# Input-projection chunk order (value projection moved to the end) and the waits and logits banks at the start of attention

A Trainium2 kernel in raw Bass, reviewed for correctness before it was run.

## The reference

~~~python
import math
import jax, jax.numpy as jnp
from jax import lax
import numpy as np
D_MODEL = 1024
BATCH = 1
SEQ = 512
DEPTH = 1
HGRN_HEADS = 4
HGRN_DK = 128
HGRN_DV = 128
HGRN_WIDTH = HGRN_HEADS * HGRN_DV
HGRN_CHUNK = 64
ATT_HEADS = 8
ATT_DH = 64
ATT_WIDTH = ATT_HEADS * ATT_DH
IDX_HEADS = 8
IDX_DIM = 64
TOPK_MAX = 256
Q_BLOCK = 128
N_BUCKETS = 32
MAX_DISTANCE = 128
MIX_WIDTH = HGRN_WIDTH + ATT_WIDTH
FFN_HIDDEN = -(-8 * D_MODEL // (3 * 256)) * 256
EPS = 1e-6
PROJ_SIZES = (HGRN_HEADS * HGRN_DK,
              HGRN_HEADS * HGRN_DK,
              HGRN_WIDTH,
              HGRN_WIDTH,
              ATT_WIDTH,
              ATT_WIDTH,
              ATT_WIDTH,
              IDX_HEADS * IDX_DIM,
              IDX_DIM,
              IDX_HEADS)
PROJ_TOTAL = sum(PROJ_SIZES)
PROJ_SPLITS = tuple(int(v) for v in np.cumsum(PROJ_SIZES)[:-1])
kernel_name = "hymba_hgrn2_dsa_sandwich_block"
def rmsnorm(x, gain):
    xf = x.astype(jnp.float32)
    xf = xf * lax.rsqrt(jnp.mean(xf * xf, axis=-1, keepdims=True) + EPS)
    return (xf * gain.astype(jnp.float32)).astype(x.dtype)
def hgrn2_mixer(q, f_logit, i, g, lb, gnorm):
    B, S, _ = q.shape
    C = HGRN_CHUNK
    nc = S // C
    f32 = jnp.float32
    qf = jax.nn.silu(q.astype(f32))
    f = lb + (1.0 - lb) * jax.nn.sigmoid(f_logit.astype(f32))
    log_f = jnp.log(f)
    kf = 1.0 - f
    vf = i.astype(f32)
    def to_chunks(t, d):
        return t.reshape(B, nc, C, HGRN_HEADS, d).transpose(1, 0, 3, 2, 4)
    xs = (to_chunks(qf, HGRN_DK), to_chunks(kf, HGRN_DK),
          to_chunks(vf, HGRN_DV), to_chunks(log_f, HGRN_DK))
    causal = jnp.tril(jnp.ones((C, C), dtype=bool))[None, None, :, :, None]
    def step(state, chunk):
        qb, kb, vb, gb = chunk
        b = jnp.cumsum(gb, axis=2)
        diff = b[:, :, :, None, :] - b[:, :, None, :, :]
        decay = jnp.exp(jnp.where(causal, diff, -jnp.inf))
        scores = jnp.einsum('bhtk,bhtsk,bhsk->bhts', qb, decay, kb)
        o = (jnp.einsum('bhts,bhsv->bhtv', scores, vb)
             + jnp.einsum('bhtk,bhkv->bhtv', qb * jnp.exp(b), state))
        b_last = b[:, :, -1:, :]
        new_state = (jnp.exp(b_last[:, :, 0, :])[..., None] * state
                     + jnp.einsum('bhsk,bhsv->bhkv', kb * jnp.exp(b_last - b), vb))
        return new_state, o
    s0 = jnp.zeros((B, HGRN_HEADS, HGRN_DK, HGRN_DV), f32)
    _, o = lax.scan(step, s0, xs)
    o = o.transpose(1, 0, 3, 2, 4).reshape(B, S, HGRN_HEADS, HGRN_DV)
    o = rmsnorm(o, gnorm).reshape(B, S, HGRN_WIDTH)
    return (o * jax.nn.silu(g.astype(f32))).astype(q.dtype)
def t5_bucket(n):
    n = jnp.maximum(n, 0)
    max_exact = N_BUCKETS // 2
    nf = jnp.maximum(n, 1).astype(jnp.float32)
    large = max_exact + (jnp.log(nf / max_exact) / math.log(MAX_DISTANCE / max_exact)
                         * (N_BUCKETS - max_exact)).astype(jnp.int32)
    large = jnp.minimum(large, N_BUCKETS - 1)
    return jnp.where(n < max_exact, n, large)
def dsa_mixer(q, k, v, q_idx, k_idx, w_idx, rel_bias):
    B, S = q.shape[0], q.shape[1]
    top = min(TOPK_MAX, S // 4)
    nb = S // Q_BLOCK
    f32 = jnp.float32
    scale = ATT_DH ** -0.5
    k_idx32 = k_idx.astype(f32) * (IDX_DIM ** -0.5)
    w32 = w_idx.astype(f32) * (IDX_HEADS ** -0.5)
    bias_tab = rel_bias.astype(f32)
    key_pos = jnp.arange(S, dtype=jnp.int32)
    gather = jax.vmap(lambda src, idx: src[idx])
    def blocks(t):
        return t.reshape((B, nb, Q_BLOCK) + t.shape[2:]).swapaxes(0, 1)
    def one_block(xs):
        qb, qib, wb, blk = xs
        qpos = blk * Q_BLOCK + jnp.arange(Q_BLOCK, dtype=jnp.int32)
        causal = key_pos[None, :] <= qpos[:, None]
        dots = jnp.einsum('bqhd,bsd->bqhs', qib.astype(f32), k_idx32)
        score = jnp.einsum('bqh,bqhs->bqs', wb, jax.nn.relu(dots))
        score = jnp.where(causal[None], score, -jnp.inf)
        _, sel = lax.top_k(score, top)
        k_sel = gather(k, sel)
        v_sel = gather(v, sel)
        dist = qpos[None, :, None] - sel
        bias = bias_tab[t5_bucket(dist)]
        logits = (jnp.einsum('bqhd,bqkhd->bqhk', qb, k_sel).astype(f32) * scale
                  + bias.transpose(0, 1, 3, 2))
        logits = jnp.where((dist >= 0)[:, :, None, :], logits, -jnp.inf)
        p = jax.nn.softmax(logits, axis=-1)
        return jnp.einsum('bqhk,bqkhd->bqhd', p.astype(v.dtype), v_sel)
    out = lax.map(one_block, (blocks(q), blocks(q_idx), blocks(w32),
                              jnp.arange(nb, dtype=jnp.int32)))
    return out.swapaxes(0, 1).reshape(B, S, ATT_WIDTH)
def setup_inputs(seed: int = 0) -> dict:
    key = jax.random.key(seed)
    ks = jax.random.split(key, 14)
    f32 = jnp.float32
    n = lambda k, shape, s: jax.random.normal(k, shape, f32) * s
    return {
        "x": n(ks[0], (BATCH, SEQ, D_MODEL), 1.0),
        "w_in": n(ks[1], (DEPTH, D_MODEL, PROJ_TOTAL), D_MODEL ** -0.5),
        "lb_logits": n(ks[2], (DEPTH + 1, HGRN_HEADS * HGRN_DK), 0.5),
        "hgrn_gnorm": 1.0 + n(ks[3], (DEPTH, HGRN_DV), 0.1),
        "rel_bias": n(ks[4], (N_BUCKETS, ATT_HEADS), 0.5),
        "w_o": n(ks[5], (DEPTH, MIX_WIDTH, D_MODEL), MIX_WIDTH ** -0.5),
        "norm_pre_mix": 1.0 + n(ks[6], (DEPTH, D_MODEL), 0.1),
        "norm_post_mix": 1.0 + n(ks[7], (DEPTH, D_MODEL), 0.1),
        "norm_pre_ffn": 1.0 + n(ks[8], (DEPTH, D_MODEL), 0.1),
        "norm_post_ffn": 1.0 + n(ks[9], (DEPTH, D_MODEL), 0.1),
        "w_gate": n(ks[10], (DEPTH, D_MODEL, FFN_HIDDEN), D_MODEL ** -0.5),
        "w_up": n(ks[11], (DEPTH, D_MODEL, FFN_HIDDEN), D_MODEL ** -0.5),
        "w_down": n(ks[12], (DEPTH, FFN_HIDDEN, D_MODEL), FFN_HIDDEN ** -0.5),
    }
def reference(x, w_in, lb_logits, hgrn_gnorm, rel_bias, w_o, norm_pre_mix, norm_post_mix,
              norm_pre_ffn, norm_post_ffn, w_gate, w_up, w_down):
    B, S, _ = x.shape
    lb_all = jnp.cumsum(jax.nn.softmax(lb_logits.astype(jnp.float32), axis=0), axis=0)
    for l in range(DEPTH):
        h = rmsnorm(x, norm_pre_mix[l])
        proj = jnp.einsum('bsd,de->bse', h, w_in[l])
        hq, hf, hi, hg, aq, ak, av, iq, ik, iw = jnp.split(proj, PROJ_SPLITS, axis=-1)
        y_a = hgrn2_mixer(hq, hf, hi, hg, lb_all[l], hgrn_gnorm[l])
        y_b = dsa_mixer(aq.reshape(B, S, ATT_HEADS, ATT_DH),
                        ak.reshape(B, S, ATT_HEADS, ATT_DH),
                        av.reshape(B, S, ATT_HEADS, ATT_DH),
                        iq.reshape(B, S, IDX_HEADS, IDX_DIM), ik, iw, rel_bias)
        y = jnp.einsum('bse,ed->bsd', jnp.concatenate([y_a, y_b.astype(y_a.dtype)], axis=-1), w_o[l])
        x = x + rmsnorm(y, norm_post_mix[l])
        h = rmsnorm(x, norm_pre_ffn[l])
        ff = jax.nn.silu(jnp.einsum('bsd,df->bsf', h, w_gate[l])) * jnp.einsum('bsd,df->bsf', h, w_up[l])
        ff = jnp.einsum('bsf,fd->bsd', ff, w_down[l])
        x = x + rmsnorm(ff, norm_post_ffn[l])
    return x
_drawn_inputs = setup_inputs
def setup_inputs(seed=0):
    import zlib
    import numpy as np
    out = dict(_drawn_inputs(seed))
    spreads = {}
    factors = {}
    for name, (base, spread) in spreads.items():
        noise = np.random.default_rng([zlib.crc32(name.encode()), seed]).standard_normal(out[name].shape)
        drawn = base * np.exp(spread * noise) if base else spread * noise
        out[name] = __import__('jax').numpy.asarray(drawn.astype(out[name].dtype))
    for name, factor in factors.items():
        out[name] = (out[name] * factor).astype(out[name].dtype)
    return out
~~~

## The kernel before

This version passed the check below.

Parts that the change does not touch are left out, as marked.

~~~python
from contextlib import ExitStack
import numpy as np
import concourse.bass as bass
from concourse import mybir
P = 128
F32 = mybir.dt.float32
F32R = mybir.dt.float32r
U32 = mybir.dt.uint32
ALU = mybir.AluOpType
ACT = mybir.ActivationFunctionType
HEADS_A, DK = 4, 128
HEADS_B, DH = 8, 64
TOPK_MAX = 256
N_BUCKETS, MAX_DISTANCE = 32, 128
EPS = 1e-6
FUTURE = -2.0e38
TAKEN = -3.0e38
CLOSED = -1.0e30
def bucket_onehot(seq):
    exact = N_BUCKETS // 2
    n = np.maximum(seq - 1 - np.arange(seq + P), 0)
    large = exact + (np.log(np.maximum(n, 1) / exact) / np.log(MAX_DISTANCE / exact)
                     * (N_BUCKETS - exact) + 1e-9).astype(np.int64)
    bucket = np.where(n < exact, n, np.minimum(large, N_BUCKETS - 1))
    return (np.arange(N_BUCKETS)[:, None] == bucket[None, :]).astype(np.float32)
def hymba_layer(nc, x, w_in, lb_logits, hgrn_gnorm, rel_bias, w_o, norm_pre_mix, norm_post_mix,
                norm_pre_ffn, norm_post_ffn, w_gate, w_up, w_down, onehot, out):
    _, S, D = x.shape
    F = w_gate.shape[2]
    TB = S // P
    KT = D // P
    FT = F // P
    W = HEADS_A * DK
    TOP = min(TOPK_MAX, S // 4)
    assert (S, D, W, TB, KT, FT, TOP) == (512, 1024, 512, 4, 8, 22, 128)
    CH = KT * 256
    x_d, out_d = x[0], out[0]
    wi, wo, wg, wu, wd = w_in[0], w_o[0], w_gate[0], w_up[0], w_down[0]
    NEAR = 2 * P
    grow = nc.dram_tensor("bias_row", [HEADS_B, S + P], F32, kind="Internal").ap()
    vscr = nc.dram_tensor("odd_v_rows", [TB // 2, P, W], F32, kind="Internal").ap()
    vmir = nc.dram_tensor("odd_v_rows_mirror", [TB // 2, P, W], F32, kind="Internal").ap()
    gscr = nc.dram_tensor("bias_by_distance", [HEADS_B, P, NEAR + P], F32, kind="Internal").ap()
    SEG = {"f": W, "q": 0, "i": 2 * W, "g": 3 * W, "aq": 4 * W, "ak": 5 * W, "av": 6 * W, "iq": 7 * W}
    chunks = [("iq", 0), ("iq", 1), ("ikw", 0)]
    chunks += [(s, c) for s in ("f", "q", "i", "av", "g", "aq", "ak") for c in range(2)]
    J_WO = len(chunks)
    chunks += [("wo", c) for c in range(KT // 2)]
    J_FF = len(chunks)
    for c in range(FT // 2):
        chunks += [("gate", c), ("up", c)]
    J_DN = len(chunks)
    chunks += [("down", c) for c in range(FT // 2)]
    NCH = len(chunks)
    IKW = DH + HEADS_B
    groups = []
    for j in range(J_WO):
        for m in range(1 if chunks[j][0] == "ikw" else 2):
            groups.append((j, chunks[j][0], chunks[j][1], m))
    first_group = {}
    for g, (j, kind, c, m) in enumerate(groups):
        first_group.setdefault(kind, g)
    LEVELS = [64, 32, 16, 8, 4, 2, 1]
    G_L0 = first_group["i"] + 1
    LEVEL_AT = {G_L0 + l: l for l in range(len(LEVELS))}
    G_DIAG = G_L0 + len(LEVELS)
    G_ENDS, G_OFF, G_REC, G_YNORM, G_YTURN, G_YGATE = (G_DIAG + n for n in (1, 2, 3, 5, 9, 10))
    PAIRS = [(c, s) for c in range(TB) for s in range(c)]
    G_TOPK = first_group["f"] + 2
    UNITS = TB * HEADS_B
    DOTS = (TB - 1) * HEADS_B
    TURN_LAG, PV_LAG = 3, 5
    TURN_BANK = (4, 6, 2, 4)
    with ExitStack() as ctx:
        def sb(name, shape, dt=F32):
            return ctx.enter_context(nc.sbuf_tensor(name, shape, dt))
        def sem(name):
            return ctx.enter_context(nc.semaphore(name))
        PS = ctx.enter_context(nc.psum_tensor("PS", [P, 8, 512], F32))
        hT_hi = sb("hT_hi", [P, KT, S], F32R)
        hT_lo = sb("hT_lo", [P, KT, S], F32R)
        raw = sb("raw", [P, 2, CH])
        w_hi = sb("w_hi", [P, 2, CH], F32R)
        w_lo = sb("w_lo", [P, 2, CH], F32R)
        ident = sb("ident", [P, P])
        lmask = sb("lmask", [P, len(LEVELS), 2, 64])
        mirror = sb("mirror", [P, P])
        M0 = sb("M0", [P, P])
        iw = sb("iw", [P, TB, HEADS_B])
        ss = sb("ss", [P, 40])
        ms = sb("ms", [P, 40])
        rstd = sb("rstd", [P, 40])
        mhalf = sb("mhalf", [P, 16])
        lbt = sb("lbt", [P, 2, HEADS_A])
        lbw = sb("lbw", [P, 6, HEADS_A])
        gn = sb("gn", [P, 1])
        eB = sb("eB", [P, HEADS_A, TB])
        top8 = sb("top8", [P, 8])
        far = sb("far", [P, HEADS_B])
        mx = sb("mx", [P, UNITS])
        nm = sb("nm", [P, UNITS])
        sm = sb("sm", [P, UNITS])
        rs = sb("rs", [P, UNITS])
        N1, N2 = FT * 2 * S, 7936
        low = ExitStack()
        A1 = low.enter_context(nc.sbuf_tensor("A1", [P, N1], F32))
        low.close()
        with ExitStack() as low:
            low.enter_context(nc.sbuf_tensor("A1_front", [P, 6144], F32))
            QK = low.enter_context(nc.sbuf_tensor("QK", [P, 3, HEADS_B, S], F32R))
        with ExitStack() as low:
            low.enter_context(nc.sbuf_tensor("A1_most", [P, 18432], F32))
            w_x = low.enter_context(nc.sbuf_tensor("w_x", [P, 2, CH], F32R))
        ff = sb("ff", [P, FT, 2, S], F32R)
        A2 = sb("A2", [P, N2])
        def a1(o, n):
            return A1[:, o:o + n]
        QS, QX, KS = QK[:, 0], QK[:, 1], QK[:, 2]
        gT, ya, av = a1(0, 2048), a1(2048, 2048), a1(4096, 2048)
        gain_in, iwT = a1(4096, 1024), a1(5120, 512)
        V = a1(6144, 2048)
        Z = [a1(8192, 2048), a1(10240, 2048)]
        Vn = a1(19456, 1024).rearrange("p (m n) -> p m n", m=2)
        K1 = a1(20480, 1024)
        Sd = a1(12288, 2048).rearrange("p (c n) -> p c n", c=TB)
        So = a1(14336, 3072).rearrange("p (i n) -> p i n", i=len(PAIRS))
        UX, LX = a1(17408, 512), a1(17920, 512)
        xin = a1(18432, 4096).rearrange("p (t d) -> p t d", t=TB)
        rl = [a1(18432, 512), a1(18944, 512)]
        BM = [a1(18432, 512), a1(18944, 512), a1(3072, 512)]
        QK_BANK = (0, 1, 7)
        Pb = [a1(19456 + 512 * i, 512) for i in range(4)]
        PT = [a1(21504 + 512 * i, 512) for i in range(2)]
        yb = [a1(2048, 512), a1(2560, 512)]
        scr = [a1(6144 + 1024 * i, 1024) for i in range(TB)]
        qT, kT = A2[:, 0:2048], A2[:, 2048:4096]
        x2 = A2[:, 0:4096].rearrange("p (t d) -> p t d", t=TB)
        bT = A2[:, 4096:6144]
        oh_sb, tab, g_sb = A2[0:N_BUCKETS, 4096:4736], A2[0:N_BUCKETS, 4736:4744], A2[0:HEADS_B, 4768:5408]
        gain_mid = A2[:, 4096:6144].rearrange("p (a d) -> p a d", a=2)
        sig = [A2[:, 4096:4608], A2[:, 4608:5120]]
        fraw = [A2[:, 5120:5632], A2[:, 5632:6144]]
        SC = {1: A2[:, 6144:6400], 2: A2[:, 6400:6784], 3: A2[:, 6784:7296]}
        gain_out = A2[:, 6144:7168]
        raw_ikw = A2[:, 7296:7296 + KT * IKW]
        Bh = A2[:, 0:4096].rearrange("p (h c) -> p h c", h=HEADS_B)
        junk = a1(18432, 1024)
        junk_mid = a1(10240, 1024)
        s_x = [sem(f"x_landed{t}") for t in range(TB)]
        s_gin = sem("gain_in_landed")
        s_small = sem("small_landed")
        s_raw = [sem(f"raw_landed{i}") for i in range(2)]
        s_ikw = sem("ikw_raw_landed")
        s_hi = sem("w_hi_ready")
        s_lo = sem("w_lo_ready")
        STACKED = [g for g in range(len(groups)) if groups[g][1] in ("iq", "ikw", "aq", "ak")]
        s_rows = sem("row_chunk_used")
        s_ss = sem("sumsq_ready")
        s_rs = sem("rstd_ready")
        s_pool = sem("pool_chain")
        s_dve = sem("dve_chain")
        s_const = sem("const_ready")
        s_hx = sem("h_ready")
        s_hps = sem("hT_psum")
        s_hhi = sem("hT_hi_ready")
        s_hlo = sem("hT_lo_ready")
        s_proj = sem("proj_done")
        s_ev = [sem(f"proj_evacuated{b}") for b in range(4)]
        s_sig = sem("silu_sigmoid_ready")
        s_lbm = sem("lb_max_sub")
        s_lbe = sem("lb_exp")
        s_gps = sem("bias_row_psum")
        s_gsb = sem("bias_row_sbuf")
        s_grow = sem("bias_row_stored")
        s_gst = sem("bias_rows_spread")
        s_far = sem("far_bias_landed")
        s_bh = sem("bias_tile_landed")
        s_bfar = sem("far_bias_spread")
        s_sth = sem("stack_hi_ready")
        s_iwp = sem("w_idx_psum")
        s_iws = sem("w_idx_ready")
        s_dot = sem("idx_dots")
        s_rl = sem("idx_relu")
        s_sc = sem("idx_score")
        s_fut = sem("score_causal")
        s_mask = sem("mask_ready")
        s_f = sem("forget_ready")
        s_ln = sem("log_f_ready")
        s_b = sem("cumsum_ready")
        s_rst = sem("scan_reset_ready")
        s_D = sem("level_exponent")
        s_E = sem("level_exp")
        s_Z = sem("level_operands")
        s_lvl = sem("level_scores_psum")
        s_ma = sem("level_merged")
        s_vs = sem("odd_v_rows_stored")
        s_vm = sem("odd_v_rows_mirrored")
        s_vr = sem("odd_v_rows_landed")
        s_eb = sem("chunk_decay")
        s_off = sem("offdiag_psum")
        s_ofs = sem("offdiag_sbuf")
        s_o = sem("hgrn_o_psum")
        s_half = sem("half_of_squares")
        s_ya = sem("hgrn_o_sbuf")
        s_yn = sem("hgrn_y_normed")
        s_yt = sem("hgrn_yT_psum")
        s_yg = sem("hgrn_yT_gated")
        s_bm = sem("bias_mask")
        s_qk = sem("logits_psum")
        s_nm = sem("neg_max")
        s_ex = sem("exp_done")
        s_ptp = sem("probsT_psum")
        s_pts = [sem("probsT_sbuf_even"), sem("probsT_sbuf_odd")]
        s_pv = sem("pv_done")
        s_yb = sem("attention_y_normed")
        s_ybt = sem("attention_yT_psum")
# ... lines 217 to 235 left out
        def indexer_beside(g):
            n = (g - first_group["f"]) * KT - 6
            return range(min(max(n, 0), DOTS), min(max(n + KT, 0), DOTS))
        def level_bank(l, p):
            return 4 + 2 * (l % 2) + p
        def last_of_chunk(g):
            return g + 1 == len(groups) or groups[g + 1][0] != groups[g][0]
        def evacuated(eng, g):
            eng.wait_ge(s_ev[g % 4], g // 4 + 1)
        NORMS = [("in", t) for t in range(TB)] + [("hgrn", 0)]
# ... lines 246 to 256 left out
        def used(eng, j):
            if j < J_WO:
                eng.wait_ge(s_proj, sum(g[0] <= j for g in groups))
            elif j < J_FF:
                eng.wait_ge(*((s_wo, TB) if j >= J_FF - 2 else (s_rows, j - J_WO + 1)))
# ... lines 262 to 265 left out
        def raw_src(j):
            kind, c = chunks[j]
            if kind == "ikw":
                return wi[:, 8 * W:8 * W + IKW].rearrange("(k p) n -> p k n", p=P)
# ... lines 270 to 275 left out
        J_IKW = 2
# ... lines 277 to 287 left out
        W_SLOT = {J_FF - 1: 2, J_FF: 0, J_FF + 1: 1, J_FF + 2: 2}
# ... lines 289 to 300 left out
        def view(t, j):
            kind = chunks[j][0]
            if kind == "ikw":
                return t[:, 0:KT * IKW].rearrange("p (k n) -> p k n", k=KT)
# ... lines 305 to 339 left out
        def _(pool):
# ... lines 341 to 381 left out
            for l, z in enumerate(LEVELS):
# ... lines 383 to 395 left out
                if l == 3:
                    for e in range(2):
                        k5 = chunks_of(kT, e).rearrange("p m (n u z) -> p m n u z", u=2, z=1)[:, :, :, e, :]
                        pool.tensor_copy(rows_of(K1, 1, e), k5)
            pool.wait_ge(s_lvl, 2 * len(LEVELS))
            for e in range(2):
                b3 = in_row_order(bT, e)
# ... lines 403 to 405 left out
            pool.wait_ge(s_gst, 16)
            pool.wait_ge(s_lvl, 2 * len(LEVELS) + TB)
            pool.wait_ge(s_Z, len(LEVELS) + 2)
            for h in range(HEADS_B):
                pool.dma_start(Bh[:, h, S - NEAR:S], bass.AP(tensor=gscr.tensor, offset=h * P * (NEAR + P) + P - 1,
                                                             ap=[[NEAR + P - 1, P], [1, NEAR]])).then_inc(s_bh, 16)
            pool.wait_ge(s_far, 16)
            pool.tensor_copy(Bh[:, :, 0:S - NEAR], far[:, :].unsqueeze(2).to_broadcast([P, HEADS_B, S - NEAR])
                             ).then_inc(s_bfar, 1)
            pool.wait_ge(s_E, len(LEVELS) + 2)
            pool.wait_ge(s_eb, 1)
            for a, gain in enumerate((norm_post_mix, norm_pre_ffn)):
# ... lines 418 to 425 left out
            for u in range(UNITS):
# ... lines 427 to 434 left out
                M = M0[:, :] if b == 0 else SC[b]
# ... lines 436 to 449 left out
        def _(act):
# ... lines 451 to 481 left out
            def evac(g):
                j, kind, c, m = groups[g]
                act.wait_ge(s_proj, g + 1)
                ps = PS[:, g % 4, :]
                done = s_ev[g % 4]
                h = 2 * c + m
                if kind in ("iq", "aq"):
                    if kind == "aq":
                        act.wait_ge(s_o, TB)
                    for e in range(2):
                        scale = DH ** -0.5 if kind == "aq" else 1.0
                        act.activation(QS[0:DH, 2 * h + e, :], ps[e * DH:(e + 1) * DH, :], ACT.Copy, scale=scale)
                        o = act.activation(QX[DH:P, 2 * h + e, :], ps[e * DH:(e + 1) * DH, :], ACT.Copy, scale=scale)
                    o.then_inc(s_sth, 1)
                elif kind == "ak":
                    for e in range(2):
                        o = act.activation(KS[0:DH, 2 * h + e, :], ps[e * DH:(e + 1) * DH, :], ACT.Copy)
# ... lines 499 to 503 left out
                elif kind == "f":
                    if g == first_group["f"]:
                        act.wait_ge(s_grow, 16)
                    act.activation(hb(kT, h), ps, ACT.Sigmoid).then_inc(done, 1)
                elif kind in ("q", "g"):
                    act.activation(hb(qT if kind == "q" else gT, h), ps, ACT.Sigmoid).then_inc(s_sig, 1)
                elif kind == "i":
# ... lines 511 to 513 left out
                    if (c, m) == (1, 1):
                        for i in range(4):
                            evacuated(act, first_group["i"] + i)
                        act.dma_start(vscr.rearrange("m p n -> p m n"), Vn).then_inc(s_vs, 16)
                else:
# ... lines 519 to 521 left out
                    elif (c, m) == (0, 1):
                        act.wait_ge(s_vm, 16)
                        act.dma_start(V.rearrange("p (m e n) -> p m e n", e=2, n=W)[:, :, 1, :],
                                      vmir.rearrange("m p n -> p m n")).then_inc(s_vr, 16)
                    act.activation(av.rearrange("p (t n) -> p t n", t=TB)[:, 2 * m:2 * m + 2, c * 256:(c + 1) * 256],
                                   ps.rearrange("p (t n) -> p t n", t=2), ACT.Copy).then_inc(done, 1)
            def level_exp(l):
                act.wait_ge(s_D, l + 1)
                D = Z[l % 2] if LEVELS[l] > 1 else late(l)
                act.activation(D, D, ACT.Exp).then_inc(s_E, 1)
            for g, (j, kind, c, m) in enumerate(groups):
                if g in LEVEL_AT:
                    level_exp(LEVEL_AT[g])
# ... lines 535 to 541 left out
                if last_of_chunk(g) and j + 2 <= J_WO:
                    split(j + 2)
                if g == first_group["q"] - 1:
                    act.wait_ge(s_f, 1)
                    act.activation(Z[0], bT, ACT.Ln).then_inc(s_ln, 1)
                if g == G_DIAG:
                    b4 = bT.rearrange("p (h c t) -> p h c t", h=HEADS_A, c=TB)
                    act.activation(eB[:, :, :], b4[:, :, :, P - 1], ACT.Exp).then_inc(s_eb, 1)
                    act.wait_ge(s_lvl, 2 * (len(LEVELS) - 1))
                    act.activation(Z[1], bT, ACT.Exp).then_inc(s_E, 1)
                    act.wait_ge(s_D, len(LEVELS) + 1)
                    act.activation(Z[0], Z[0], ACT.Exp).then_inc(s_E, 1)
                if g == G_OFF:
                    for i in range(len(PAIRS)):
                        act.wait_ge(s_off, i + 1)
                        act.activation(So[:, i, :], PS[:, 4 + i % 4, :], ACT.Copy).then_inc(s_ofs, 1)
# ... lines 558 to 566 left out
            def y_hi_a(h):
                if h == 0:
                    act.wait_ge(s_yg, TB)
                    used(act, J_WO - 1)
                act.activation(hT_hi[:, h, :], hb(gT, h), ACT.Copy).then_inc(s_yhi, 1)
# ... lines 572 to 635 left out
        def _(dve):
# ... lines 637 to 670 left out
            def silu_mul(g):
                j, kind, c, m = groups[g]
                n_sig = g - first_group["q"] if kind == "q" else g - first_group["g"] + 4
                dve.wait_ge(s_sig, n_sig + 1)
                dst = hb(qT if kind == "q" else gT, 2 * c + m)
# ... lines 676 to 702 left out
            def chunk_ends():
                dve.wait_ge(s_E, len(LEVELS) + 1)
                link(dve.tensor_tensor(Z[1], Z[1], qT, ALU.mult))
                dve.wait_ge(s_E, len(LEVELS) + 2)
                link(dve.tensor_tensor(Z[0], Z[0], kT, ALU.mult))
                dve.wait_ge(s_eb, 1)
# ... lines 709 to 714 left out
            def diagonal():
                dve.wait_ge(s_ma, 2 * len(LEVELS))
                for c in range(TB):
                    dve.wait_ge(s_lvl, 2 * len(LEVELS) + c + 1)
                    own = (ident, mirror)[c % 2]
                    dve.copy_predicated(Sd[:, c, :].rearrange("p (h t) -> p h t", t=P),
                                        own[:, :].bitcast(U32).unsqueeze(1).to_broadcast([P, HEADS_A, P]),
                                        PS[:, 4 + c, :].rearrange("p (h t) -> p h t", t=P)).then_inc(s_ma, 1)
            def y_gate():
                for h in range(HEADS_A):
                    evacuated(dve, first_group["g"] + h)
                for t in range(TB):
                    dve.wait_ge(s_yt, t + 1)
                    v = gT.rearrange("p (h t) -> p h t", t=S)[:, :, t * P:(t + 1) * P]
                    dve.scalar_tensor_tensor(out=v, in0=PS[:, 4 + t, :].rearrange("p (h t) -> p h t", t=P),
                                             scalar=gn[:, 0:1], in1=v, op0=ALU.mult, op1=ALU.mult).then_inc(s_yg, 1)
            def stack_lo(g):
                j, kind, c, m = groups[g]
                dve.wait_ge(s_sth, STACKED.index(g) + 1)
                ps = PS[:, g % 4, :]
                h = 2 * c + m
                scale = DH ** -0.5 if kind == "aq" else 1.0
                for e in range(1 if kind == "ikw" else 2):
                    p, i = ps[e * DH:(e + 1) * DH, :], 0 if kind == "ikw" else 2 * h + e
                    if kind in ("iq", "aq"):
                        hi = (QX[DH:P, i, :] if e else QS[0:DH, i, :]).bitcast(F32)
                        outs = (QS[DH:P, i, :], QX[0:DH, i, :])
# ... lines 742 to 747 left out
            def evac(g):
                if g in STACKED:
                    stack_lo(g)
                elif groups[g][1] in ("q", "g"):
                    silu_mul(g)
            def level_operands(l):
                z = LEVELS[l]
                dve.wait_ge(s_E, l + 1)
                if l == 0:
                    for h in range(HEADS_A):
                        evacuated(dve, first_group["q"] + h)
                u3 = late(l).rearrange("p (n z) -> p n z", z=z)
                o = dve.tensor_tensor(u3, u3, upper(qT, z)[:, :, 1, :], ALU.mult)
# ... lines 761 to 764 left out
                o.then_inc(s_Z, 1)
            for g, (j, kind, _, m) in enumerate(groups):
                if g in LEVEL_AT:
                    level_operands(LEVEL_AT[g])
# ... lines 769 to 789 left out
                if g >= G_TOPK:
                    topk_rounds(2 if g < G_L0 - 4 or g > G_REC else 1)
                if g == first_group["q"] - 1:
                    for h in range(HEADS_A):
                        evacuated(dve, first_group["f"] + h)
                        o = dve.tensor_scalar(hb(bT, h), hb(kT, h), lbw[:, 5, h:h + 1], lbw[:, 4, h:h + 1],
                                              ALU.mult, ALU.add)
# ... lines 797 to 799 left out
                    o.then_inc(s_f, 1)
                elif g == first_group["q"] + 1:
                    dve.wait_ge(s_ln, 1)
                    dve.wait_ge(s_rst, 1)
# ... lines 804 to 837 left out
            for i in range(UNITS + PV_LAG):
                if i < UNITS:
# ... lines 840 to 842 left out
                    if i >= 4:
                        dve.wait_ge(s_ptp, i - 3)
                    link(dve.tensor_tensor_reduce(Pb[i % 4][:, 0:n], PS[:, QK_BANK[i % 3], 0:n], BM[i % 3][:, 0:n], 1.0,
                                                  -3.4e38, ALU.add, ALU.max, mx[:, i:i + 1]))
                    dve.tensor_scalar(nm[:, i:i + 1], mx[:, i:i + 1], -1.0, None, ALU.mult).then_inc(s_nm, 1)
# ... lines 848 to 920 left out
        def _(pe):
# ... lines 922 to 934 left out
            def project(g):
                j, kind, _, m = groups[g]
                pe.wait_ge(s_lo, j + 1)
                w = w_split(j)
                if g >= 4:
                    evacuated(pe, g - 4)
                if kind in ("i", "av"):
                    for tt in range(2):
                        t = 2 * m + tt
# ... lines 944 to 948 left out
                else:
                    feature_group(w, m, IKW if kind == "ikw" else P, g % 4, 0, S, s_proj,
                                  (lambda k: indexer_dot(g, k)) if len(indexer_beside(g)) else None)
            def turn(src, bank):
                for k in range(KT):
# ... lines 954 to 959 left out
            def indexer_dot(g, k):
                u = (g - first_group["f"]) * KT + k - 6
                if u == 0:
                    evacuated(pe, first_group["ikw"])
                    for t in range(TB):
                        o = pe.transpose(PS[:, 6, t * HEADS_B:(t + 1) * HEADS_B], iwT[DH:IKW, t * P:(t + 1) * P],
# ... lines 966 to 969 left out
                    if u >= 2:
                        pe.wait_ge(s_rl, u - 1)
                    stacked_dots(PS[:, 4 + u % 2, 0:(b + 1) * P], b, h, 0).then_inc(s_dot, 1)
            def level(l):
                pe.wait_ge(s_Z, l + 1)
                if l == 1:
                    pe.wait_ge(s_iws, 1)
                for p in range(TB // 2):
                    if l >= 2:
                        pe.wait_ge(s_ma, 2 * (l - 2) + p + 1)
                    for h in range(HEADS_A):
                        m = h * (TB // 2) + p
                        a = early(l)[:, m * P:(m + 1) * P] if LEVELS[l] > 1 else K1[:, m * P:(m + 1) * P]
                        o = pe.matmul(PS[:, level_bank(l, p), h * P:(h + 1) * P], a, late(l)[:, m * P:(m + 1) * P],
                                      start=True, stop=True)
                    o.then_inc(s_lvl, 1)
            def diagonals():
                for c in range(TB):
                    if c < 2:
                        pe.wait_ge(s_ma, 2 * (len(LEVELS) - 1) + c + 1)
                    for h in range(HEADS_A):
                        o = pe.matmul(PS[:, 4 + c, h * P:(h + 1) * P], hb(kT, h)[:, c * P:(c + 1) * P],
                                      hb(qT, h)[:, c * P:(c + 1) * P], start=True, stop=True)
                    o.then_inc(s_lvl, 1)
            def between_chunks():
                pe.wait_ge(s_Z, len(LEVELS) + 2)
                for i, (c, s) in enumerate(PAIRS):
                    if i < 4:
                        pe.wait_ge(s_ma, 2 * len(LEVELS) + i + 1)
                    else:
                        pe.wait_ge(s_ofs, i - 3)
                    for h in range(HEADS_A):
                        q = UX[:, h * P:(h + 1) * P] if c == 3 and s < 2 else hb(Z[1], h)[:, c * P:(c + 1) * P]
                        k = LX[:, h * P:(h + 1) * P] if c > 1 and s == 0 else hb(Z[0], h)[:, s * P:(s + 1) * P]
                        o = pe.matmul(PS[:, 4 + i % 4, h * P:(h + 1) * P], k, q, start=True, stop=True)
                    o.then_inc(s_off, 1)
            def recurrence_out():
                pe.wait_ge(s_ofs, len(PAIRS))
                pe.wait_ge(s_ma, 2 * len(LEVELS) + TB)
                for g in range(4):
                    evacuated(pe, first_group["i"] + g)
                pe.wait_ge(s_vr, 16)
                for c in range(TB):
                    for h in range(HEADS_A):
                        for s in range(c + 1):
                            S_t = Sd[:, c, :] if s == c else So[:, PAIRS.index((c, s)), :]
                            o = pe.matmul(PS[:, 4 + c, h * P:(h + 1) * P], S_t[:, h * P:(h + 1) * P],
                                          V[:, s * W + h * DK:s * W + (h + 1) * DK], start=(s == 0), stop=(s == c))
                    o.then_inc(s_o, 1)
            def turn_y():
                pe.wait_ge(s_yn, 1)
                for t in range(TB):
                    for h in range(HEADS_A):
                        o = pe.transpose(PS[:, 4 + t, h * P:(h + 1) * P],
                                         ya[:, t * W + h * DK:t * W + (h + 1) * DK], ident[:, :])
                    o.then_inc(s_yt, 1)
            pe.wait_ge(s_small, 64)
            pe.matmul(PS[0:HEADS_B, 0, :], tab, oh_sb[:, 0:S], start=True, stop=True)
            pe.matmul(PS[0:HEADS_B, 1, 0:P], tab, oh_sb[:, S:S + P], start=True, stop=True).then_inc(s_gps, 1)
            pe.wait_ge(s_const, 1)
            for t in range(TB):
                pe.wait_ge(s_hx, t + 1)
                if t == 3:
                    pe.wait_ge(s_hlo, 1)
                turn(xin[:, t, :], TURN_BANK[t])
            pe.wait_ge(s_gsb, 1)
            pe.wait_ge(s_lo, 1)
            pe.wait_ge(s_hlo, 2)
            for m in range(2):
                feature_group(w_split(0), m, P, m, 0, S // 2, None)
            pe.wait_ge(s_hlo, TB)
            for m in range(2):
                feature_group(w_split(0), m, P, m, S // 2, S, s_proj)
            for g in range(2, len(groups)):
                project(g)
                if g in LEVEL_AT:
                    level(LEVEL_AT[g])
                elif g == G_DIAG:
                    diagonals()
                elif g == G_OFF:
                    between_chunks()
                elif g == G_REC:
                    recurrence_out()
                elif g == G_YTURN:
                    turn_y()
            for g in range(first_group["av"], len(groups)):
                evacuated(pe, g)
            def turn_y_b(b):
                pe.wait_ge(s_yb, b + 1)
                if b >= 1:
                    pe.wait_ge(s_ylo, HEADS_A + b)
                for k in range(4):
                    o = pe.transpose(PS[:, 6, k * P:(k + 1) * P], yb[b % 2][:, k * P:(k + 1) * P], ident[:, :])
                o.then_inc(s_ybt, 1)
            for i in range(UNITS + PV_LAG):
                if i < UNITS:
                    b, h = divmod(i, HEADS_B)
                    if i == 2:
                        pe.wait_ge(s_yg, TB)
                    if i >= 3:
                        pe.wait_ge(s_nm, i - 2)
                    stacked_dots(PS[:, QK_BANK[i % 3], 0:(b + 1) * P], b, h, h).then_inc(s_qk, 1)
                if i >= PV_LAG:
                    u = i - PV_LAG
                    b, h = divmod(u, HEADS_B)
                    pe.wait_ge(s_pts[u % 2], u // 2 + 1)
                    if u == 0:
                        pe.wait_ge(s_yg, TB)
                    if h == 0 and b >= 2:
                        pe.wait_ge(s_yb, b - 1)
                    for s in range(b + 1):
                        o = pe.matmul(PS[:, 4 + b % 2, h * DH:(h + 1) * DH], PT[u % 2][:, s * P:(s + 1) * P],
                                      av[:, s * W + h * DH:s * W + (h + 1) * DH], start=(s == 0), stop=(s == b))
                    o.then_inc(s_pv, 1)
                if TURN_LAG <= i < UNITS + TURN_LAG:
                    u = i - TURN_LAG
                    pe.wait_ge(s_ex, u + 1)
                    if u >= 2:
                        pe.wait_ge(s_pts[u % 2], u // 2)
                    for s in range(u // HEADS_B + 1):
                        o = pe.transpose(PS[:, 2 + u % 2, s * P:(s + 1) * P], Pb[u % 4][:, s * P:(s + 1) * P],
                                         ident[:, :])
                    o.then_inc(s_ptp, 1)
                b = block_done(i - 2)
                if b is not None:
                    turn_y_b(b)
            def row_block(j, k0, acts, t, first, last):
                w = w_split(j)
                for kk in range(2):
                    k = k0 + kk
                    for half in range(2):
                        o = passes(k, [x[:, t * P:(t + 1) * P] for x in acts(k)],
                                   [x[:, kk, half * 512:(half + 1) * 512] for x in w],
                                   PS[:, 2 * t + half, :], first and kk == 0, last and kk == 1)
                return o
            pe.wait_ge(s_ylo, HEADS_A)
            def y_parts(k):
                return hT_hi[:, k, :], hT_lo[:, k, :]
            for c in range(KT // 2 - 2):
                pe.wait_ge(s_lo, J_WO + c + 1)
                for t in range(TB):
                    if c == 0 and t == 0:
                        pe.wait_ge(s_nm, UNITS)
                    elif c == 0 and t == 1:
                        pe.wait_ge(s_pts[0], UNITS // 2)
                        pe.wait_ge(s_pts[1], UNITS // 2)
                    elif c == 0 and t == 2:
                        turn_y_b(TB - 1)
                    elif c == 0 and t == 3:
                        pe.wait_ge(s_ylo, HEADS_A + TB)
                    o = row_block(J_WO + c, 2 * c, y_parts, t, c == 0, False)
                o.then_inc(s_rows, 1)
            pe.wait_ge(s_lo, J_FF)
            for t in range(TB):
                for c in (KT // 2 - 2, KT // 2 - 1):
                    if t == 3 and c == KT // 2 - 1:
                        pe.wait_ge(s_hx, TB + 2)
                        turn(scr[1], 2)
                    o = row_block(J_WO + c, 2 * c, y_parts, t, False, c == KT // 2 - 1)
                o.then_inc(s_wo, 1)
                if t == 2:
                    pe.wait_ge(s_hx, TB + 1)
                    turn(scr[0], 0)
            pe.wait_ge(s_hlo, TB + 2)
            pe.wait_ge(s_lo, J_FF + 1)
            for m in range(2):
                feature_group(w_split(J_FF), m, P, m, 0, S // 2, None)
            pe.wait_ge(s_hx, TB + 3)
            turn(scr[2], 4)
            pe.wait_ge(s_lo, J_FF + 2)
            for m in range(2):
                if m == 1:
                    pe.wait_ge(s_hx, TB + 4)
                    turn(scr[3], 6)
                feature_group(w_split(J_FF + 1), m, P, 2 + m, 0, S // 2, None)
            pe.wait_ge(s_hlo, 2 * TB)
            for j in range(J_FF, J_DN):
                c, up = divmod(j - J_FF, 2)
                pe.wait_ge(s_lo, j + 1)
                for m in range(2):
                    if c >= 1:
                        pe.wait_ge(s_fr, 2 * (c - 1) + m + 1)
                    feature_group(w_split(j), m, P, 2 * up + m, S // 2 if c == 0 else 0, S, s_gu)
            for c in range(FT // 2):
                pe.wait_ge(s_lo, J_DN + c + 1)
                pe.wait_ge(s_flo, 2 * c + 2)
                last = c == FT // 2 - 1
                for t in (2, 3, 0, 1) if c == 0 else range(TB):
                    if c == 0 and t == 0:
                        pe.wait_ge(s_fr, FT)
                    o = row_block(J_DN + c, 2 * c, lambda k: (ff[:, k, 0, :], ff[:, k, 1, :]), t, c == 0, last)
                    if last:
                        o.then_inc(s_dn, 1)
                if not last:
                    o.then_inc(s_rows, 1)
    return nc
_INS = ['x', 'w_in', 'lb_logits', 'hgrn_gnorm', 'rel_bias', 'w_o', 'norm_pre_mix', 'norm_post_mix',
        'norm_pre_ffn', 'norm_post_ffn', 'w_gate', 'w_up', 'w_down']
_OUTS = [((1, 512, 1024), 'float32')]
def kernel(**inputs):
    import numpy as _np
    import concourse.bacc as _bacc
# ... lines 1172 to 1175 left out
    for name in _INS:
        a = _np.ascontiguousarray(inputs[name])
        arrays[f"in_{name}_dram"] = a
        args.append(nc.dram_tensor(f"in_{name}_dram", a.shape, _mybir.dt.from_np(a.dtype), kind="ExternalInput").ap())
    onehot = bucket_onehot(inputs["x"].shape[1])
    arrays["onehot_dram"] = onehot
    args.append(nc.dram_tensor("onehot_dram", onehot.shape, _mybir.dt.from_np(onehot.dtype),
                               kind="ExternalInput").ap())
    for i, (shape, dtype) in enumerate(_OUTS):
        dt = _mybir.dt.from_np(_np.dtype(dtype))
        args.append(nc.dram_tensor(f"out_{i}_dram", shape, dt, kind="ExternalOutput").ap())
    hymba_layer(nc, *args)
    r = _run(nc, [arrays], core_ids=[0])
    got = tuple(r.results[0][f"out_{i}_dram"] for i in range(len(_OUTS)))
    return got[0]
~~~

## The change

The attention value projection moves from the middle of the input-projection stream to its end, after the gate, query and key chunks. The attention loop needs `av` only at its first probabilities-times-values matmul, so the first logits can start while the last `av` groups are still being evacuated. The single wait on all late groups is split into one wait per PSUM bank, placed just before that bank's first use. `QK_BANK` is reversed, so that bank 0, which the last `av` group uses, comes last.

~~~diff
--- before.py
+++ after.py
@@ -42,9 +42,9 @@
     vmir = nc.dram_tensor("odd_v_rows_mirror", [TB // 2, P, W], F32, kind="Internal").ap()
     gscr = nc.dram_tensor("bias_by_distance", [HEADS_B, P, NEAR + P], F32, kind="Internal").ap()
     SEG = {"f": W, "q": 0, "i": 2 * W, "g": 3 * W, "aq": 4 * W, "ak": 5 * W, "av": 6 * W, "iq": 7 * W}
     chunks = [("iq", 0), ("iq", 1), ("ikw", 0)]
-    chunks += [(s, c) for s in ("f", "q", "i", "av", "g", "aq", "ak") for c in range(2)]
+    chunks += [(s, c) for s in ("f", "q", "i", "g", "aq", "ak", "av") for c in range(2)]
     J_WO = len(chunks)
     chunks += [("wo", c) for c in range(KT // 2)]
     J_FF = len(chunks)
     for c in range(FT // 2):
@@ -127,9 +127,9 @@
         UX, LX = a1(17408, 512), a1(17920, 512)
         xin = a1(18432, 4096).rearrange("p (t d) -> p t d", t=TB)
         rl = [a1(18432, 512), a1(18944, 512)]
         BM = [a1(18432, 512), a1(18944, 512), a1(3072, 512)]
-        QK_BANK = (0, 1, 7)
+        QK_BANK = (7, 1, 0)
         Pb = [a1(19456 + 512 * i, 512) for i in range(4)]
         PT = [a1(21504 + 512 * i, 512) for i in range(2)]
         yb = [a1(2048, 512), a1(2560, 512)]
         scr = [a1(6144 + 1024 * i, 1024) for i in range(TB)]
@@ -1051,9 +1051,9 @@
                 elif g == G_REC:
                     recurrence_out()
                 elif g == G_YTURN:
                     turn_y()
-            for g in range(first_group["av"], len(groups)):
+            for g in range(first_group["aq"], first_group["av"]):
                 evacuated(pe, g)
             def turn_y_b(b):
                 pe.wait_ge(s_yb, b + 1)
                 if b >= 1:
@@ -1063,27 +1063,32 @@
                 o.then_inc(s_ybt, 1)
             for i in range(UNITS + PV_LAG):
                 if i < UNITS:
                     b, h = divmod(i, HEADS_B)
-                    if i == 2:
+                    if i == 0:
                         pe.wait_ge(s_yg, TB)
+                    if i in (1, 2):
+                        evacuated(pe, len(groups) - (4, 1)[i - 1])
                     if i >= 3:
                         pe.wait_ge(s_nm, i - 2)
                     stacked_dots(PS[:, QK_BANK[i % 3], 0:(b + 1) * P], b, h, h).then_inc(s_qk, 1)
                 if i >= PV_LAG:
                     u = i - PV_LAG
                     b, h = divmod(u, HEADS_B)
                     pe.wait_ge(s_pts[u % 2], u // 2 + 1)
                     if u == 0:
-                        pe.wait_ge(s_yg, TB)
+                        for g in range(first_group["av"], len(groups)):
+                            evacuated(pe, g)
                     if h == 0 and b >= 2:
                         pe.wait_ge(s_yb, b - 1)
                     for s in range(b + 1):
                         o = pe.matmul(PS[:, 4 + b % 2, h * DH:(h + 1) * DH], PT[u % 2][:, s * P:(s + 1) * P],
                                       av[:, s * W + h * DH:s * W + (h + 1) * DH], start=(s == 0), stop=(s == b))
                     o.then_inc(s_pv, 1)
                 if TURN_LAG <= i < UNITS + TURN_LAG:
                     u = i - TURN_LAG
+                    if u < 2:
+                        evacuated(pe, len(groups) - 3 + u)
                     pe.wait_ge(s_ex, u + 1)
                     if u >= 2:
                         pe.wait_ge(s_pts[u % 2], u // 2)
                     for s in range(u // HEADS_B + 1):
~~~

## The check

The check is the build for the chip, then a run in the instruction-level simulator with its race detector on. The run must end, and the outputs must be finite and agree with the reference within bounds. The ways it can end:

A. it passes
B. a data race: two accesses to the same memory (SBUF, PSUM or DRAM) that nothing orders, a PSUM bank conflict among them
C. a semaphore race: a wait that different increments can meet, or an increment or clear that is not ordered with a wait and can change what the wait sees
D. deadlock or hang: instructions wait on each other for ever, whether the build finds the cycle, the simulator stops, or the run times out
E. NaN or inf turns up in an output or on the way
F. wrong values: finite, but they differ from the reference by more than the check allows
G. a read of memory that was never written or still holds another tile's data, or an access out of bounds
H. the build refuses the kernel: no space, an operand or instruction that the hardware rules do not allow, or a check of the builder such as low-precision accumulation
I. the chip stops the program with an error

## The review, before the run

**Group numbers.** `iq` is 0-3, `ikw` 4, `f` 5-8, `q` 9-12 and `i` 13-16 in both versions. Before, `av` was 17-20, `g` 21-24, `aq` 25-28 and `ak` 29-32. Now `g` is 17-20, `aq` 21-24, `ak` 25-28 and `av` 29-32. The recurrence schedule hangs on `G_L0 = first_group["i"] + 1` = 14, which does not move. So `G_DIAG` = 21, `G_ENDS` = 22, `G_OFF` = 23 and `G_REC` = 24 keep their values while the kinds of the groups around them change.

**Odd V rows (least trust).**
- `recurrence_out()` runs on TensorE right after `project(24)` and contains `pe.wait_ge(s_vr, 16)`.
- The only visible increment of `s_vr` is the DMA from `vmir` into `V`. It sits in ACT's `evac`, in the final `else` branch that writes `av`, under `(c, m) == (0, 1)`.
- That group was 18, well before 24. It is now 30.
- `evac` begins with `act.wait_ge(s_proj, g + 1)`, so the DMA needs `s_proj` >= 31. That means TensorE must have finished `project(30)`.
- TensorE is in order and stands inside `recurrence_out` at group 24, with `s_proj` at most 25.
- The cycle is closed: PE waits on `s_vr`, ACT's DMA waits on `s_proj`, and `s_proj` waits on PE. The hidden lines at the head of that branch cannot undo this, because the `s_proj` wait is the first line of `evac`.

**Query stack over the recurrence buffers.**
- `QS`, `QX` and `KS` cover A1 6144-18432, over `V`, `Z`, `Sd`, `So`, `UX` and `LX`. The `aq` evacuation therefore holds `act.wait_ge(s_o, TB)`.
- `s_o` comes from `recurrence_out`, which needs `s_ofs` >= 6. ACT produces `s_ofs` in its `g == G_OFF` block at iteration 23.
- The `aq` groups used to start at 25, after that block. They now start at 21.
- If ACT evacuates group g in iteration g (the call is in omitted lines), it blocks in `evac(21)` and never reaches `G_OFF`.
- In that case it may also miss the `G_DIAG` exponentials. `chunk_ends` needs `s_E` >= 9, and `between_chunks` waits for `s_Z` >= 9 behind it. This is a second cycle, probably the first to bite, and the `s_vr` cycle does not depend on it.

**Attention banks, checked and safe in themselves.**
- `av` groups 29, 30, 31 and 32 use banks 1, 2, 3 and 0.
- Logits unit 0 uses bank 7 and waits `s_yg` >= 4, after `y_gate` has read banks 4-7.
- Unit 1 uses bank 1 and waits for group 33-4 = 29. Unit 2 uses bank 0 and waits for group 33-1 = 32. Both match.
- Transposes 0 and 1 use banks 2 and 3 and wait for groups 30 and 31. Both match.
- The first PV matmul waits for all four `av` groups, so `av` is complete before it is read. Banks 4 and 5 are already covered by the `s_yg` wait at `i == 0`.
- The wait over `aq` to `ak` covers both halves of the query and key stacks.

**Counts.**
- `s_sig`: `g - first_group["g"] + 4` still numbers the gate sigmoids after the four of `q`.
- `STACKED` is built from `groups`, so the `s_sth` indices follow the new order.
- `s_ev[g % 4]` reaches `g // 4 + 1` per group, and `project(g)` waits for group g-4, so increments on one bank stay ordered.

**Memory moved in time.** `gT` at A1 0-2048 is written four groups earlier, and no visible buffer is live there. `av` is written later over `gain_in` and `iwT`, whose use is then further in the past. No new overlap appears before the stall.

**Numerics, shapes and layouts.** Weight segments are chosen by kind through `SEG`, and the `i`/`av` row form is also chosen by kind. Reordering changes no arithmetic.

The attention-side waits are carefully rebuilt. The recurrence still relies on the old places of `av` and `aq`.

A 2%, B 1%, C 0.5%, D 95%, E 0.3%, F 0.5%, G 0.4%, H 0.2%, I 0.1%

Forecast: D

## The result

The version deadlocked.

~~~text
DeadlockException: Deadlock detected!
simulate(): machine quiescent with 20 timeline(s) still parked — deadlock:
  core 0 I-1561: parked on SemWait { wait: SyncWait { sync_type: semaphore, id: 136, ant_name: Some("stack_hi_ready"), wait_mode: sem_ge_imm, wait_value: Some(6), wait_reg: None }, receive_overhead_ns: 7 }
  core 0 I-1562: parked on DeviceAcquire { device: Engine { engine: DVE, component: WAIT_STAGE }, role: OTHER, parts: DeviceParts { mask: 65535, mode: 0 } }
  core 0 I-1563: parked on DeviceAcquire { device: Engine { engine: DVE, component: WAIT_STAGE }, role: OTHER, parts: DeviceParts { mask: 65535, mode: 0 } }
  core 0 I-1564: parked on DeviceAcquire { device: Engine { engine: DVE, component: WAIT_STAGE }, role: OTHER, parts: DeviceParts { mask: 65535, mode: 0 } }
  core 0 I-1565: parked on DeviceAcquire { device: Engine { engine: DVE, component: WAIT_STAGE }, role: OTHER, parts: DeviceParts { mask: 65535, mode: 0 } }
  core 0 I-1567: parked on DeviceAcquire { device: Engine { engine: DVE, component: WAIT_STAGE }, role: OTHER, parts: DeviceParts { mask: 65535, mode: 0 } }
  core 0 I-1569: parked on DeviceAcquire { device: Engine { engine: DVE, component: WAIT_STAGE }, role: OTHER, parts: DeviceParts { mask: 65535, mode: 0 } }
  core 0 I-1571: parked on DeviceAcquire { device: Engine { engine: DVE, component: WAIT_STAGE }, role: OTHER, parts: DeviceParts { mask: 65535, mode: 0 } }
  core 0 I-325: parked on SemWait { wait: SyncWait { sync_type: semaphore, id: 150, ant_name: Some("level_operands"), wait_mode: sem_ge_imm, wait_value: Some(9), wait_reg: None }, receive_overhead_ns: 8 }
  core 0 I-3279: parked on SemWait { wait: SyncWait { sync_type: semaphore, id: 150, ant_name: Some("level_operands"), wait_mode: sem_ge_imm, wait_value: Some(9), wait_reg: None }, receive_overhead_ns: 12 }
  core 0 I-6126: parked on DeviceAcquire { device: Engine { engine: Activation, component: WAIT_STAGE }, role: OTHER, parts: DeviceParts { mask: 65535, mode: 0 } }
  core 0 I-690: parked on SemWait { wait: SyncWait { sync_type: semaphore, id: 159, ant_name: Some("hgrn_o_psum"), wait_mode: sem_ge_imm, wait_value: Some(4), wait_reg: None }, receive_overhead_ns: 8 }
  core 0 I-691: parked on DeviceAcquire { device: Engine { engine: Activation, component: WAIT_STAGE }, role: OTHER, parts: DeviceParts { mask: 65535, mode: 0 } }
  core 0 I-692: parked on DeviceAcquire { device: Engine { engine: Activation, component: WAIT_STAGE }, role: OTHER, parts: DeviceParts { mask: 65535, mode: 0 } }
[cut]
~~~

## The repair

A later version passed the same check. Against the failing version:

~~~diff
--- before.py
+++ after.py
@@ -37,19 +37,19 @@
     x_d, out_d = x[0], out[0]
     wi, wo, wg, wu, wd = w_in[0], w_o[0], w_gate[0], w_up[0], w_down[0]
     NEAR = 2 * P
     grow = nc.dram_tensor("bias_row", [HEADS_B, S + P], F32, kind="Internal").ap()
     vscr = nc.dram_tensor("odd_v_rows", [TB // 2, P, W], F32, kind="Internal").ap()
     vmir = nc.dram_tensor("odd_v_rows_mirror", [TB // 2, P, W], F32, kind="Internal").ap()
     gscr = nc.dram_tensor("bias_by_distance", [HEADS_B, P, NEAR + P], F32, kind="Internal").ap()
     SEG = {"f": W, "q": 0, "i": 2 * W, "g": 3 * W, "aq": 4 * W, "ak": 5 * W, "av": 6 * W, "iq": 7 * W}
     chunks = [("iq", 0), ("iq", 1), ("ikw", 0)]
-    chunks += [(s, c) for s in ("f", "q", "i", "g", "aq", "ak", "av") for c in range(2)]
+    chunks += [(s, c) for s in ("f", "q", "i", "av", "g", "aq", "ak") for c in range(2)]
     J_WO = len(chunks)
     chunks += [("wo", c) for c in range(KT // 2)]
     J_FF = len(chunks)
     for c in range(FT // 2):
         chunks += [("gate", c), ("up", c)]
     J_DN = len(chunks)
     chunks += [("down", c) for c in range(FT // 2)]
     NCH = len(chunks)
     IKW = DH + HEADS_B
@@ -122,19 +122,19 @@
         Z = [a1(8192, 2048), a1(10240, 2048)]
         Vn = a1(19456, 1024).rearrange("p (m n) -> p m n", m=2)
         K1 = a1(20480, 1024)
         Sd = a1(12288, 2048).rearrange("p (c n) -> p c n", c=TB)
         So = a1(14336, 3072).rearrange("p (i n) -> p i n", i=len(PAIRS))
         UX, LX = a1(17408, 512), a1(17920, 512)
         xin = a1(18432, 4096).rearrange("p (t d) -> p t d", t=TB)
         rl = [a1(18432, 512), a1(18944, 512)]
         BM = [a1(18432, 512), a1(18944, 512), a1(3072, 512)]
-        QK_BANK = (7, 1, 0)
+        QK_BANK = (0, 1, 7)
         Pb = [a1(19456 + 512 * i, 512) for i in range(4)]
         PT = [a1(21504 + 512 * i, 512) for i in range(2)]
         yb = [a1(2048, 512), a1(2560, 512)]
         scr = [a1(6144 + 1024 * i, 1024) for i in range(TB)]
         qT, kT = A2[:, 0:2048], A2[:, 2048:4096]
         x2 = A2[:, 0:4096].rearrange("p (t d) -> p t d", t=TB)
         bT = A2[:, 4096:6144]
         oh_sb, tab, g_sb = A2[0:N_BUCKETS, 4096:4736], A2[0:N_BUCKETS, 4736:4744], A2[0:HEADS_B, 4768:5408]
         gain_mid = A2[:, 4096:6144].rearrange("p (a d) -> p a d", a=2)
@@ -1027,18 +1027,20 @@
             pe.matmul(PS[0:HEADS_B, 0, :], tab, oh_sb[:, 0:S], start=True, stop=True)
             pe.matmul(PS[0:HEADS_B, 1, 0:P], tab, oh_sb[:, S:S + P], start=True, stop=True).then_inc(s_gps, 1)
             pe.wait_ge(s_const, 1)
             for t in range(TB):
                 pe.wait_ge(s_hx, t + 1)
                 if t == 3:
                     pe.wait_ge(s_hlo, 1)
                 turn(xin[:, t, :], TURN_BANK[t])
             pe.wait_ge(s_gsb, 1)
+            for _ in range(16):
+                pe.transpose(PS[:, 1, 0:P], ident[:, :], ident[:, :])
             pe.wait_ge(s_lo, 1)
             pe.wait_ge(s_hlo, 2)
             for m in range(2):
                 feature_group(w_split(0), m, P, m, 0, S // 2, None)
             pe.wait_ge(s_hlo, TB)
             for m in range(2):
                 feature_group(w_split(0), m, P, m, S // 2, S, s_proj)
             for g in range(2, len(groups)):
                 project(g)
@@ -1046,54 +1048,49 @@
                     level(LEVEL_AT[g])
                 elif g == G_DIAG:
                     diagonals()
                 elif g == G_OFF:
                     between_chunks()
                 elif g == G_REC:
                     recurrence_out()
                 elif g == G_YTURN:
                     turn_y()
-            for g in range(first_group["aq"], first_group["av"]):
+            for g in range(first_group["av"], len(groups)):
                 evacuated(pe, g)
             def turn_y_b(b):
                 pe.wait_ge(s_yb, b + 1)
                 if b >= 1:
                     pe.wait_ge(s_ylo, HEADS_A + b)
                 for k in range(4):
                     o = pe.transpose(PS[:, 6, k * P:(k + 1) * P], yb[b % 2][:, k * P:(k + 1) * P], ident[:, :])
                 o.then_inc(s_ybt, 1)
             for i in range(UNITS + PV_LAG):
                 if i < UNITS:
                     b, h = divmod(i, HEADS_B)
-                    if i == 0:
+                    if i == 2:
                         pe.wait_ge(s_yg, TB)
-                    if i in (1, 2):
-                        evacuated(pe, len(groups) - (4, 1)[i - 1])
                     if i >= 3:
                         pe.wait_ge(s_nm, i - 2)
                     stacked_dots(PS[:, QK_BANK[i % 3], 0:(b + 1) * P], b, h, h).then_inc(s_qk, 1)
                 if i >= PV_LAG:
                     u = i - PV_LAG
                     b, h = divmod(u, HEADS_B)
                     pe.wait_ge(s_pts[u % 2], u // 2 + 1)
                     if u == 0:
-                        for g in range(first_group["av"], len(groups)):
-                            evacuated(pe, g)
+                        pe.wait_ge(s_yg, TB)
                     if h == 0 and b >= 2:
                         pe.wait_ge(s_yb, b - 1)
                     for s in range(b + 1):
                         o = pe.matmul(PS[:, 4 + b % 2, h * DH:(h + 1) * DH], PT[u % 2][:, s * P:(s + 1) * P],
                                       av[:, s * W + h * DH:s * W + (h + 1) * DH], start=(s == 0), stop=(s == b))
                     o.then_inc(s_pv, 1)
                 if TURN_LAG <= i < UNITS + TURN_LAG:
                     u = i - TURN_LAG
-                    if u < 2:
-                        evacuated(pe, len(groups) - 3 + u)
                     pe.wait_ge(s_ex, u + 1)
                     if u >= 2:
                         pe.wait_ge(s_pts[u % 2], u // 2)
                     for s in range(u // HEADS_B + 1):
                         o = pe.transpose(PS[:, 2 + u % 2, s * P:(s + 1) * P], Pb[u % 4][:, s * P:(s + 1) * P],
                                          ident[:, :])
                     o.then_inc(s_ptp, 1)
                 b = block_done(i - 2)
                 if b is not None:
~~~

## Which parts matter

Each of these was run through the same check:

- only the part of the repair at lines 46 to 46 (from `chunks += [(s, c) for s in ("f", "q", "i", "g", "aq", "ak", "av") for `) of the failing version: passed the check
- only the part of the repair at lines 131 to 131 (from `QK_BANK = (7, 1, 0)`) of the failing version: deadlocked, as before
- only the part of the repair at lines 1036 to 1036 (from `pe.wait_ge(s_lo, 1)`) of the failing version: deadlocked, as before
- only the part of the repair at lines 1055 to 1055 (from `for g in range(first_group["aq"], first_group["av"]):`) of the failing version: deadlocked, as before
- only the part of the repair at lines 1067 to 1070 (from `if i == 0:`) of the failing version: deadlocked, as before
- only the part of the repair at lines 1079 to 1090 (from `for g in range(first_group["av"], len(groups)):`) of the failing version: deadlocked, as before

## Why

**The fault.** The line that deadlocks is the new chunk order, `chunks += [(s, c) for s in ("f", "q", "i", "g", "aq", "ak", "av") for c in range(2)]`. It puts `aq` in groups 21-24 instead of 25-28. The recurrence steps do not move, because they count from `G_L0 = first_group["i"] + 1` = 14. `G_DIAG` stays 21, `G_ENDS` 22, `G_OFF` 23 and `G_REC` 24. An `aq` group must follow the recurrence, since its evacuation overwrites the recurrence's buffers and so holds `act.wait_ge(s_o, TB)`. Before the change the first `aq` group was 25, just after `G_REC`. Now it is 21, before it.

**Places in code order, with the messages.**
- TensorE: `project(23)`, then `between_chunks()`, which opens with `pe.wait_ge(s_Z, len(LEVELS) + 2)`, that is 9. Then come `project(24)` and `recurrence_out()`, which increments `s_o`. The tool shows `level_operands` awaited at 9 by two instructions. This wait and the GpSimd wait before the `Bh` loads are the two such waits in the lines shown.
- VectorE: `level_operands` gives seven increments of `s_Z` in trips 14-20. The last two come later. `stack_lo(21)` waits `STACKED.index(g) + 1` = 6, after four `iq` groups and `ikw`. The tool shows `stack_hi_ready` awaited at 6, with VectorE instructions held in the wait stage behind it.
- ScalarE: `evac(21)` waits for `s_o` >= 4 before its `o.then_inc(s_sth, 1)`. The tool shows `hgrn_o_psum` awaited at 4, with Activation instructions held behind it.

So TensorE at 23 waits for VectorE's later `s_Z` increments. VectorE at group 21 waits for ScalarE's `s_sth`. ScalarE at group 21 waits for `s_o`, which TensorE gives only after its place at 23. The three wait on each other for ever.

**A second cycle, not run.** `recurrence_out()` also waits `s_vr` >= 16. The only increment in the lines shown is in the evacuation of the `(0, 1)` group of `av`, which moved from 18 to 30. That evacuation needs `s_proj` >= 31, which TensorE cannot reach while it stands at group 24. This run stopped earlier, so the cycle rests on the code alone.

**The repair.** Restoring `("f", "q", "i", "av", "g", "aq", "ak")` passed by itself. It cures the fault: `aq` starts at 25, after the recurrence, and the `s_vr` load returns to group 18.

The other parts each deadlocked as before when applied alone. They are the `QK_BANK` order, the sixteen added transposes, the range of the early `evacuated` waits, the per-bank waits of the logits loop, and the waits around the first PV matmul and transposes. With only the order restored, `range(first_group["aq"], first_group["av"])` is `range(25, 17)` and thus empty, yet that version passed.

**Not settled.** The lines that call `evac` on each engine and `chunk_ends` on VectorE are left out, as are the two last increments of `s_Z`. That `chunk_ends` gives them at `G_ENDS` is inferred from its name, from its waits on `s_E`, and from the parked state. Whether ScalarE had reached its `G_DIAG` exponentials is not shown. With the recurrence steps at their present groups and the query stack over the recurrence's buffers, keeping `av` last would need at least the odd-row load moved out of the `av` evacuation and the `aq` evacuations kept after the recurrence (not run).

## On a chip

The kernel would hang on a chip too: each of the three engines in the cycle is parked on a semaphore whose increment lies behind another parked wait, so no timing frees it. This rests on the waits in the code and on the Trainium skill's "Debugging Trainium Hangs", which names an unsatisfiable set of semaphore waits as a cause of hangs. No chip run is shown.

## The review in hindsight

The forecast was right. The step that decided it was to number the groups in both orders and notice that `G_DIAG` to `G_REC` "keep their values while the kinds of the groups around them change".

The place it trusted least, the `s_vr` wait in `recurrence_out`, is not the one that fired: TensorE stopped one group earlier, in `between_chunks`. The review did call the `aq` cycle "probably the first to bite", with `evac(21)` blocked on `s_o`, and that is the ScalarE wait the tool shows.

Its account of that cycle lacks the VectorE wait that the tool shows. It led from `s_o` back through `s_ofs` and the `G_OFF` block on ScalarE, and perhaps through `chunk_ends` on VectorE waiting on `s_E`, with `between_chunks` waiting for `s_Z` behind it. VectorE was in fact stopped on `stack_hi_ready` at 6. `stack_lo` opens with `dve.wait_ge(s_sth, STACKED.index(g) + 1)`, and for group 21 that is 6, so following the first `aq` group onto VectorE would have shown this. The review looked at `STACKED` only as a count and found that the indices "follow the new order". That is true, but it does not ask when the increment can come.

## What to carry to other kernels

When the order of work items in a list changes, find every step whose place is a fixed offset from one item, and list which items now fall before and after it. For each item that moved, take its waits and increments on every engine and check that no wait precedes, in its own engine's order, the work that leads to its increment. Right counts and indices are not enough: here they followed the new order and the kernel still deadlocked. Trace the side effects an item carries as well, such as a load issued from its evacuation.
